# A change to a kernel

A Trainium2 kernel in raw Bass. Each change is traced through the code before it is run; then its result is given, and at the end why.

## The inputs

From the reference program:

~~~python
D_MODEL = 1024
BATCH = 1
SEQ = 256
DEPTH = 1
GRID_W = 64
CTX_LEN = 256
N_HEADS = 6
QK_NOPE_DIM = 128
QK_ROPE_DIM = 64
V_HEAD_DIM = 128
Q_LORA_RANK = 384
KV_LORA_RANK = 256
MLA_WIDTH = N_HEADS * V_HEAD_DIM
FOURIER_GROUPS = 4
FOURIER_GROUP_DIM = 64
FOURIER_WIDTH = FOURIER_GROUPS * FOURIER_GROUP_DIM
MIX_WIDTH = MLA_WIDTH + FOURIER_WIDTH
IN_PROJ_WIDTH = FOURIER_WIDTH + Q_LORA_RANK + KV_LORA_RANK + QK_ROPE_DIM
ROPE_BASE = 10000.0
Q_BLOCK = 128
N_EXPERTS = 32
TOP_K = 4
D_FF = 1024
SWIGLU_LIMIT = 7.0
SWIGLU_ALPHA = 1.702
EXPERT_BLOCK = 128
RMS_EPS = 1e-6
N_MOD = 6
D_A = D_MODEL // 2
GMLP_GROUPS = 4
GMLP_CHUNK = 128
D_B = D_MODEL // 2
CONV_WIDTH = 31
HEAD_DIM = 64
N_HEADS_2 = D_MODEL // 128
D_C = N_HEADS_2 * HEAD_DIM
MOBA_BLOCK = 256
MOBA_TOPK = 3
Q_CHUNK = 128
N_BRANCH = 3
D_BRANCH = 512
W_IN_COLS = 3 * D_A + 3 * D_B + 4 * D_C + N_BRANCH * D_MODEL
ALPHA = (2 * DEPTH) ** 0.25
BETA = (8 * DEPTH) ** -0.25
LN_EPS = 1e-5
DEPTH_3 = 2
N_MOD_3 = 9
def setup_inputs(seed=0):
    out = dict(first_inputs(seed))
    for name, value in second_inputs(seed + 1).items():
        if name != "x":
            out[name + "_2"] = value
    for name, value in third_inputs(seed + 2).items():
        if name != "x":
            out[name + "_3"] = value
    return out
def setup_inputs(seed=0):
    import zlib
    import numpy as np
    out = dict(_drawn_inputs(seed))
    spreads = {}
    factors = {'norm_ffn_post': 2.742,
     'norm_q_lat': 6.343,
     'b_gate': 8.0,
     'b_up': 8.0,
     'b_down': 8.0,
     'mod_b_3': 5.453,
     'norm_g_3': 3.539,
     'pool_scale_3': 6.277,
     'diff_lambda_3': 8.0,
     'diff_subln_g_3': 7.573}
    for name, (base, spread) in spreads.items():
        noise = np.random.default_rng([zlib.crc32(name.encode()), seed]).standard_normal(out[name].shape)
        drawn = base * np.exp(spread * noise) if base else spread * noise
        out[name] = jnp.asarray(drawn.astype(out[name].dtype))
    for name, factor in factors.items():
        out[name] = (out[name] * factor).astype(out[name].dtype)
    return out
~~~

## The kernel

This version passes the check below. Parts that the changes do not touch are left out, as marked.

~~~python
from contextlib import ExitStack, contextmanager
import concourse.bass as bass
import numpy as np
from concourse import mybir
F32 = mybir.dt.float32
F32R = mybir.dt.float32r
I32 = mybir.dt.int32
ALU = mybir.AluOpType
ACT = mybir.ActivationFunctionType
AX = mybir.AxisListType.X
P = 128
D = 1024
SEQ = 256
TT = SEQ // P
KT = D // P
RMS_EPS = 1e-6
LN_EPS = 1e-5
PIECE = 1024
H_MLA, NOPE, ROPE, VDIM = 6, 128, 64, 128
# ... lines 20 to 24 left out
SLOTS = 64
ITEMS = E + SEQ * TOPK // SLOTS
# ... lines 27 to 29 left out
LAYERS, DFF3, MODS3 = 2, 2816, 9
H3, DH3 = 8, 64
# ... lines 32 to 43 left out
class Signal:
    def __init__(self, nc, name, unit=1):
        self.sem, self.unit = nc.alloc_semaphore(name=name), unit
        self.sent, self.seen, self.turn, self.base = 0, {}, 0, 0
    def up(self):
        self.sent += self.unit
        return self.sem, self.unit
    def own(self, back=0):
        return self.sem, self.turn + (self.sent - back * self.unit)
    def next(self, eng, n=1):
        who = eng.engine
        self.seen[who] = self.seen.get(who, self.base) + n * self.unit
        return self.sem, self.turn + self.seen[who]
    def passed(self, eng, n):
        self.next(eng, n)
    def catch_up(self, eng, back=0):
        self.seen[eng.engine] = self.sent - back * self.unit
    def ahead(self, n=1):
        return self.sem, self.base + n * self.unit
@contextmanager
def turns(eng, count, *per_turn):
    with eng.Fori(0, count) as i:
        before = [(s.sent, s.seen.get(eng.engine, s.base)) for s, _ in per_turn]
# ... lines 67 to 69 left out
        for (s, n), (sent, seen) in zip(per_turn, before):
# ... lines 71 to 73 left out
            if dsent:
                s.sent += (count - 1) * n * s.unit
            if dseen:
                s.seen[eng.engine] += (count - 1) * n * s.unit
class Core:
    def __init__(self, ctx, nc, ins, out):
        self.nc, self.ins, self.out, self.ctx = nc, ins, out, ctx
        self.bank = [ctx.enter_context(nc.psum_tensor(f"bank{b}", [P, 512], F32)) for b in range(8)]
# ... lines 82 to 88 stand in the diff
        self.ones = sb("ones", [P, P])
        self.vec, n = {}, 0
        for group in VECTORS:
            for name, rows in group:
                self.vec[name] = n
# ... lines 94 to 98 left out
    def hold(self, name, shape):
        return self.ctx.enter_context(self.nc.sbuf_tensor(name, shape, F32, side="right"))
    def load_root(self, act):
        self.nc.scalar.activation(self.spare_column[:], self.ones[:, 0:1], ACT.Sqrt)
    def warm(self, pe, b, n):
        for _ in range(n):
            self.nc.tensor.matmul(self.bank[b][:, 0:P], self.ones[:], self.ones[:], start=True, stop=True)
    def clear_signals(self):
        self.nc.clear_and_free_semaphores([signal.sem for signal in self.stage_signals])
        self.stage_signals = []
# ... lines 109 to 114 left out
    def column(self, name, at=0, n=1):
        a = self.vec[name] + at
        return self.cols[:, a:a + n]
    def claim(self, pe, b):
        if self.filled[b].sent:
            pe.wait_ge(self.emptied[b].sem, self.filled[b].turn + self.filled[b].sent)
    def read(self, eng, b):
        return self.emptied[b].sem, self.filled[b].turn + self.filled[b].seen[eng.engine]
    def copied(self, pe, *banks):
# ... lines 124 to 131 stand in the diff
            signal.base, signal.seen = signal.sent, {}
        return self
    def __exit__(self, *a):
        return self.ctx.__exit__(*a)
# ... lines 136 to 142 stand in the diff
        return self.sem(name, 16)
    def block(self):
        return self.ctx.enter_context(self.nc.Block())
class RowTiles:
    def __init__(self, core, st, groups, home):
        self.core, self.tiles = core, []
        for group in groups:
            total, first = sum(r for _, r in group), core.vec[group[0][0]]
            for a in range(0, total, P):
                n = len(self.tiles)
                self.tiles.append((home[:, n, :], st.landed(f"rows{n}"), min(P, total - a), first + a, group, a))
    def sync(self, sp):
        for tile, landed, rows, _, group, a in self.tiles:
            r = 0
            if len(group) == 1:
                src = self.core.ins[group[0][0]]
                sp.dma_start(tile[0:rows, :], src[a:a + rows, :]).then_inc(*landed.up())
            else:
                for name, n in group:
                    sp.dma_start(tile[r:r + n, :], self.core.ins[name]).then_inc(*landed.up())
                    r += n
    def tensor(self, pe, b, first, end):
        at = self.tiles[first][3]
        for tile, landed, rows, column, group, _ in self.tiles[first:end]:
            pe.wait_ge(*landed.next(pe, len(group)))
            last = self.core.nc.tensor.transpose(self.core.bank[b][:, column - at:column - at + rows], tile[0:rows, :],
                                                 self.core.ident[0:rows, 0:rows])
        return last
    def columns(self, first, end):
        return self.tiles[first][3], self.tiles[end - 1][3] + self.tiles[end - 1][2]
class Constants:
    def __init__(self, core, st):
        self.core, self.nc, self.ins = core, core.nc, core.ins
        self.rows = RowTiles(core, st, VECTORS[:1], st.sb("rows", [P, 1, P]))
        self.ident_in = st.landed("ident_in")
        self.c_in = st.landed("c_in")
        self.craw = st.sb("craw", [P, len(CONDITIONS), KT])
        self.zeroed, self.conditioned = st.sem("pad_zeroed"), st.sem("conditioned")
# ... lines 181 to 188 left out
    def scalar(self, act):
        nc, core = self.nc, self.core
        act.wait_ge(*self.c_in.next(act, len(CONDITIONS)))
        act.wait_ge(*self.zeroed.next(act))
        for k in range(2):
            nc.scalar.activation(core.cpad[:, :, k], self.craw[:, k, :], ACT.Silu).then_inc(*self.conditioned.up())
        nc.scalar.activation(core.cact[:], self.craw[:, 2, :], ACT.Silu)
    def tensor(self, pe):
        self.core.claim(pe, 5)
        self.rows.tensor(pe, 5, 0, 1).then_inc(*self.core.filled[5].up())
    def vector(self, dve):
        first, end = self.rows.columns(0, 1)
        dve.wait_ge(*self.core.filled[5].next(dve))
        self.nc.vector.tensor_copy(self.core.cols[:, first:end], self.core.bank[5][:, 0:end - first])\
            .then_inc(*self.core.emptied[5].up())
def add_rows(dve, signal, c, src, dst, first=True, before=(None, None), bias=None):
    vec, half, done = dve, PIECE // 2, list(before)
    for j in range(src.shape[1]):
        for h in range(2):
# ... lines 208 to 215 left out
            sent = signal(j, h)
# ... lines 217 to 219 left out
class SideSums:
    def __init__(self, st, w, first, n_pieces, acc, n_turns, slot=None, bias=None):
        self.st, self.rows, self.acc, self.first = st, KT // 2, acc, first
        self.per_turn = n_pieces // n_turns
        self.n_pieces, self.before, self.n_turns = n_pieces, n_pieces % n_turns, n_turns
# ... lines 225 to 229 left out
        self.step = st.sem("side_step")
# ... lines 231 to 236 left out
    def gpsimd(self, pool, ready=None):
# ... lines 238 to 272 left out
class Norm:
    def __init__(self, st, x, hT, scale=None, shift=None, tag="", normalise=False, xn=None,
                 squared=False):
        self.st, self.x, self.hT, self.scale, self.shift = st, x, hT, scale, shift
        self.normalise, self.squared = normalise or scale is not None, squared
# ... lines 278 to 287 left out
    def scalar(self, act):
        self.scalar_rows(act)
        self.scalar_columns(act)
# ... lines 291 to 301 left out
        nc, core = self.st.nc, self.st.core
# ... lines 303 to 315 left out
    def vector(self, dve):
        self.vector_rows(dve)
        self.vector_columns(dve)
    def vector_rows(self, dve):
        vec = self.st.nc.vector
# ... lines 321 to 336 left out
        nc, core = self.st.nc, self.st.core
# ... lines 338 to 350 left out
    def tensor(self, pe, wait=True):
        nc, core = self.st.nc, self.st.core
# ... lines 353 to 369 left out
    def __init__(self, st, banks, row, y, junk):
        self.st, self.banks, self.row, self.y, self.junk = st, banks, row, y, junk
        self.small = st.sb("post_small", [P, 4, TT])
        self.sq = st.sb("post_sq", [P, TT, 2])
        self.squared, self.total, self.root, self.inv, self.added = [st.sem(f"post_{n}") for n in (
            "squared", "total", "root", "inv", "added")]
    def parts(self):
        for t in range(TT):
            for n in range(2):
                yield t, n, self.banks[2 * t + n], slice(n * 512, (n + 1) * 512)
    def scalar(self, act):
        core, run = self.st.core, self.st.nc.scalar.activation
# ... lines 382 to 392 left out
        core, vec, small = self.st.core, self.st.nc.vector, self.small
# ... lines 394 to 406 left out
def squares_of_x(core, act, added, banks):
    for t in range(TT):
        for n in range(2):
            act.wait_ge(*added.next(act))
            core.nc.scalar.activation(core.bank[banks[2 * t + n]][:], core.x[:, t, n * 512:(n + 1) * 512], ACT.Square,
                                      accum_out=core.sq[:, t, n:n + 1])
def mla(core):
    nc, ins = core.nc, core.ins
    tab = ins["tables"]
    with Stage(core, "mla") as st:
# ... lines 417 to 435 left out
        small_in, w_in_in = st.landed("small_in"), [st.landed(f"w_in_in{i}") for i in range(2)]
# ... lines 437 to 500 left out
            def _(pool):
                prep.gpsimd(pool)
                nc.gpsimd.memset(brows[:], 0.0).then_inc(*zeroed.up())
                nc.gpsimd.memset(wf[:], 0.0)
                nc.gpsimd.memset(sums[:], 0.0).then_inc(*sums_zeroed.up())
# ... lines 506 to 557 left out
        with Stage(core, "mla_heads") as s1:
# ... lines 559 to 590 left out
            step = s1.sem("step")
            SC = float(NOPE + ROPE) ** -0.5
# ... lines 593 to 600 left out
            def ready(eng, what):
                b, n = at[what]
                eng.wait_ge(core.filled[b].sem, n)
                return core.bank[b]
# ... lines 605 to 1092 left out
    first = j // ROWS * ROWS * P + j % ROWS
    return slice(first, first + (P - 1) * ROWS + 1, ROWS)
def route(core, item, gatesT, info, first_slot, expert_of, weights_of, n_items, ends_of, weights):
    nc, ins = core.nc, core.ins
# ... lines 1097 to 1101 left out
        w_in, b_in, small_in = st.landed("w_in"), st.landed("b_in"), st.landed("small_in")
        norm = Norm(st, core.x, core.hT, core.mod1[:, 5, :], core.mod1[:, 4, :], squared=True)
# ... lines 1104 to 1113 left out
        step, topped, exped, gated, masked, chosen, listed = [st.sem(n) for n in (
            "step", "topped", "exped", "gated", "masked", "chosen", "listed")]
        logits_copied, x_copied, xs_done = st.sem("logits_copied"), st.sem("x_copied"), st.sem("xs_done")
        by_expert = lambda a: a.rearrange("p t e -> p e t")
        block = st.block()
# ... lines 1119 to 1214 left out
            def then(op, signal=step):
                op.then_inc(*signal.up())
                dve.wait_ge(*signal.own())
# ... lines 1218 to 1289 left out
    def __init__(self, st):
        self.nc, self.ins, self.parts = st.nc, st.core.ins, KT // ROWS
        self.all = st.sb("raw", [P, 3 * self.parts * ROWS * D])
        self.raw = [self.all[:, i * ROWS * D:(i + 1) * ROWS * D].rearrange("p (k n) -> p k n", n=D)
                    for i in range(3 * self.parts)]
        self.landed = [st.sem(f"landed{i}").sem for i in range(3 * self.parts)]
    def load(self, sp, which, m, free=None):
        which = which if not isinstance(which, int) else slice(which, which + 1)
# ... lines 1298 to 1304 left out
def experts_tiled(core, item, y, gatesT, info, first_slot, expert_of, weights_of, n_items, ends_of, weights):
    nc, ins = core.nc, core.ins
    PARTS, C, HALF = KT // ROWS, 512, 64
    PIECES = 3 * PARTS
    raw, landed = weights.raw, weights.landed
    with Stage(core, "tiled") as st:
# ... lines 1311 to 1313 left out
        gate, up, sig, act_s = [st.sb(n, [P, KT * SLOTS]) for n in ("gate", "up", "sig", "act_s")]
# ... lines 1315 to 1319 left out
        LEAST = E
        items = nc.values_load(n_items[0:1, 0:1], min_val=LEAST, max_val=ITEMS)
        sem = lambda n: st.sem(n).sem
        used = [sem(f"used{i}") for i in range(PIECES)]
        g_copied, u_copied, y_copied = [sem(f"{n}_copied") for n in "guy"]
        g_turned, u_turned = sem("g_turned"), sem("u_turned")
        g_taken, u_taken, g_ready, sig_ready, act_ready = [sem(n) for n in (
            "g_taken", "u_taken", "g_ready", "sig_ready", "act_ready")]
# ... lines 1328 to 1330 left out
        own = sem("own")
        OWN = 9
        block = st.block()
# ... lines 1334 to 1372 left out
            def up(e, expert):
                after(pe, u_taken, e)
                product(expert, 1, U, lambda kt: tiles(xs)[:, kt % 4, kt // 4, :])
# ... lines 1376 to 1542 left out
    nc, ins = core.nc, core.ins
# ... lines 1544 to 1551 left out
        weights = core.experts_w
        item = FirstItem(st)
        route(core, item, gatesT, info, first_slot, expert_of, weights_of, n_items, ends_of, weights)
        core.ring = core.hold("ring", [P, 2, 4096])
        core.slot_in = [Signal(nc, f"slot_in{s}", 16) for s in range(2)]
        experts_tiled(core, item, y, gatesT, info, first_slot, expert_of, weights_of, n_items, ends_of, weights)
def second(core):
    nc, ins = core.nc, core.ins
    tab = ins["tables"]
    with Stage(core, "second") as st:
        pT = core.big
        A_U, A_V, A_G, B_VAL, B_GLU, B_G, C_Q, C_K, C_V, C_G, MERGE = range(0, 44, 4)
# ... lines 1564 to 1568 left out
        ring = core.ring
# ... lines 1570 to 1593 left out
        norm = Norm(st, core.x, core.hT)
# ... lines 1595 to 1599 left out
        SC = DH2 ** -0.5
        block = st.block()
# ... lines 1602 to 1767 left out
        def _(pool):
            side.gpsimd(pool)
            nc.gpsimd.memset(glu[:, :, 0:CONV - 1], 0.0).then_inc(*S["padded"].up())
# ... lines 1771 to 1800 left out
            run(glu[:, :, 0:SEQ], tiles(B_GLU), ACT.Square).then_inc(*S["squared"].up())
# ... lines 1802 to 1821 left out
        def _(dve):
            bank, vec, step = core.bank, nc.vector, S["step"]
            def then(op, signal=step):
                op.then_inc(*signal.up())
                dve.wait_ge(*signal.own())
# ... lines 1827 to 1946 left out
            for n in range(3):
                for q in range(4):
                    b = 4 + q
                    gate, mixed = tiles(MERGE + 8 * n + 2 * q, 2), mixedT[:, 2 * q:2 * q + 2, :]
# ... lines 1951 to 1980 left out
class FfnWeights:
    F = 256
    def __init__(self, core):
        flat = core.big[:].rearrange("p a b -> p (a b)")
        self.ins = core.ins
        self.wgu = flat[:, 0:8192].rearrange("p (s m k n) -> p s m k n", s=2, m=2, k=KT)
        self.wd = flat[:, 8192:12288].rearrange("p (s f n) -> p s f n", s=2, f=2)
        self.spare = flat[:, 12288:16384]
        self.gu_in = [Signal(core.nc, f"gu_in{s}", 16) for s in range(2)]
        self.wd_in = [Signal(core.nc, f"wd_in{s}", 16) for s in range(2)]
    @staticmethod
    def slots(layer, which):
        return (0, 1) if which == 0 else (1, 0)
    def load_gu(self, sp, layer, which, s, at):
        w_gu = self.ins["ffn_w_gu_3"][layer, which].rearrange("(k p) n -> p k n", p=P)
        for m in range(2):
            sp.dma_start(self.wgu[:, s, m], w_gu[:, :, at(m * DFF3)]).then_inc(*self.gu_in[s].up())
# ... lines 1998 to 2000 left out
    def step(self, n):
        return lambda o: slice(o + n * self.F, o + (n + 1) * self.F)
# ... lines 2003 to 2006 left out
class Seven:
    ORDER = ("p1", "p2", "p4", "p5", "p6", "p7", "p3")
    HALF = KT // 2
    def __init__(self, st, hT, turned, sums):
        self.st, self.nc, self.hT, self.t, self.s = st, st.nc, hT, turned, sums
        self.t_ready, self.summed, self.p1_ready = [st.sem(n) for n in ("t_ready", "summed", "p1_ready")]
        self.step = st.sem("seven_step")
    def vector_tokens(self, dve):
        core, half = self.st.core, self.HALF
# ... lines 2016 to 2027 left out
    def vector_weights(self, dve, w):
        half, s = self.HALF, self.s
# ... lines 2030 to 2037 left out
    def tensor(self, pe, w, first):
        core, half, t, s, hT = self.st.core, self.HALF, self.t, self.s, self.hT
        block = lambda f, r: lambda m, k: w[:, m, half * r + k, f * P:(f + 1) * P]
# ... lines 2041 to 2047 left out
        for i, name in enumerate(self.ORDER):
# ... lines 2049 to 2053 left out
            if name in sums:
                pe.wait_ge(*self.summed.next(pe, sums[name]))
            left, right = factors[name]
# ... lines 2057 to 2065 left out
    def scalar(self, act, out):
        core = self.st.core
        act.wait_ge(*core.filled[4].next(act))
        self.nc.scalar.activation(out[:, 0, :, 0:P], core.bank[4][:, 0:2 * P].rearrange("p (m n) -> p m n", m=2),
                                  ACT.Copy).then_inc(*self.p1_ready.up())
    def vector(self, dve, out, u):
        core, vec, step = self.st.core, self.nc.vector, self.step
        p = {name: core.bank[4 + i // 2][:, (i % 2) * 2 * P:(i % 2 + 1) * 2 * P].rearrange("p (m n) -> p m n", m=2)
             for i, name in enumerate(self.ORDER)}
        c11, c12, c21, c22 = out[:, 0, :, 0:P], out[:, 0, :, P:], out[:, 1, :, 0:P], out[:, 1, :, P:]
        u2, u3, u4 = [u[:, i] for i in range(3)]
# ... lines 2077 to 2079 left out
        dve.wait_ge(*self.p1_ready.next(dve))
        dve.wait_ge(*core.filled[6].next(dve))
        op(u2, c11, p["p6"]).then_inc(*step.up())
        op(c11, c11, p["p2"]).then_inc(*core.emptied[4].up())
        dve.wait_ge(*step.own())
        op(u3, u2, p["p7"]).then_inc(*core.emptied[6].up())
        op(u4, u2, p["p5"]).then_inc(*step.up())
        dve.wait_ge(*core.read(dve, 6))
        op(c22, u3, p["p5"])
        op(c21, u3, p["p4"], ALU.subtract).then_inc(*core.emptied[5].up())
        dve.wait_ge(*core.filled[7].next(dve))
        dve.wait_ge(*step.own())
        op(c12, u4, p["p3"]).then_inc(*core.emptied[7].up())
    def turn_vector(self, core):
        return [*[(core.filled[b], 2) for b in range(4, 8)], *[(core.emptied[b], 2) for b in range(4, 8)],
                (self.step, 4), (self.p1_ready, 2), (self.summed, 8)]
def ffn(core, layer, which, scale, shift, gate, beside=None, following=None, early=None, finish=()):
    nc, ins = core.nc, core.ins
    F = FfnWeights.F
    steps = DFF3 // F
# ... lines 2100 to 2106 stand in the diff
        norm = Norm(st, core.x, core.hT, scale, shift,
                    xn=weights.spare[:, 0:TT * D].rearrange("p (t n) -> p t n", t=TT), squared=True)
        sums_of_weights = st.sb("sums_of_weights", [P, 4 * KT * P])[:] if beside else core.ring[:, 0, :]
        seven = Seven(st, core.hT, weights.spare[:, TT * D:].rearrange("p (i k n) -> p i k n", i=4, n=P),
                      sums_of_weights.rearrange("p (i m k n) -> p i m k n", i=4, m=2, n=P))
        wd_used, silu_ready, act_ready, step, added = [st.sem(n) for n in (
            "wd_used", "silu_ready", "act_ready", "step", "added")]
        n_turns = (steps - 3) // 2
# ... lines 2115 to 2118 left out
        pool_row_in, raw_gate, gate_done = st.landed("pool_row_in"), st.sem("raw_gate"), st.sem("gate_done")
# ... lines 2120 to 2122 left out
        block = st.block()
# ... lines 2124 to 2135 left out
        def _(sp):
            if early:
                early(sp)
            def load(s, at, to=(layer, which), down_used=None):
                sp.wait_ge(*core.filled[7].next(sp))
                weights.load_gu(sp, *to, s, at)
                sp.wait_ge(*(down_used or wd_used.next(sp)))
# ... lines 2143 to 2152 left out
        def _(pe):
            bank = core.bank
            norm.tensor(pe, wait=False)
            def up(s, first=False):
                pe.wait_ge(*gu_in[s].next(pe, 2))
                seven.tensor(pe, wgu[:, s], first)
            def down(s, start=False, stop=False):
# ... lines 2160 to 2174 left out
            seen_by_pe = [x.seen.get(pe.engine, 0) for x in gu_in]
# ... lines 2176 to 2219 left out
        def _(act):
            norm.scalar(act)
            def silus(again=True):
                if again:
                    act.wait_ge(*act_ready.next(act))
                seven.scalar(act, gu)
                act.wait_ge(*core.emptied[7].next(act))
                nc.scalar.activation(gu[:, :, 0, :], gu[:, :, 0, :], ACT.Silu).then_inc(*silu_ready.up())
# ... lines 2228 to 2237 left out
            for i, (part, _, gate_row, own) in enumerate(finish):
# ... lines 2239 to 2242 left out
                for h in range(2):
                    act.wait_ge(*core.filled[b_of(n)].next(act))
                    nc.scalar.activation(gate_row[:, h * 512:(h + 1) * 512], core.bank[b_of(n)][:], ACT.Copy,
                                         scale=1.0 if part == 1 else 0.5).then_inc(*core.emptied[b_of(n)].up())
                    if own is not None:
                        act.wait_ge(*core.read(act, b_of(n)))
# ... lines 2249 to 2253 left out
        def _(dve):
            vec = nc.vector
            def weight_sums(s):
                dve.wait_ge(*gu_in[s].next(dve, 2))
                seven.vector_weights(dve, wgu[:, s])
            def products(s, following_sums=None, again=True):
                if again:
                    dve.wait_ge(*act_ready.own())
# ... lines 2262 to 2264 left out
                dve.wait_ge(*silu_ready.next(dve))
                vec.tensor_tensor(actT[:, s], gu[:, :, 0, :], gu[:, :, 1, :], ALU.mult).then_inc(*act_ready.up())
# ... lines 2267 to 2285 left out
            for part, to, *_ in finish:
                b = b_of(n)
                columns = core.bank[b][:].rearrange("p (j q h r) -> p q r h j", j=4, q=2, h=2)
                by_half = lambda a: a.rearrange("p (h j) -> p h j", h=2)
                dve.wait_ge(*core.filled[b].next(dve))
                vec.tensor_copy(by_half(core.mod3[:, to, 2 * part, :]), columns[:, 0, 0]).then_inc(*step.up())
                vec.scalar_tensor_tensor(by_half(core.mod3[:, to, 2 * part + 1, :]), columns[:, 1, 0], 1.0,
                                         by_half(core.column("norm_g_3", (to * 3 + part) * KT, KT)), ALU.add, ALU.mult)\
# ... lines 2294 to 2299 stand in the diff
        for n in range(2):
            b, o = banks[2 * t + n], slice(n * 512, (n + 1) * 512)
            dve.wait_ge(*core.filled[b].next(dve))
            vec.tensor_tensor(junk[:, t, o], core.bank[b][:], gate[:, o], ALU.mult).then_inc(*core.emptied[b].up())
            dve.wait_ge(*core.read(dve, b))
            vec.tensor_tensor(core.x[:, t, o], core.x[:, t, o], junk[:, t, o], ALU.add).then_inc(*added.up())
class PoolTables:
    def __init__(self, core, st):
        self.core, self.ins = core, core.ins
        G = len(WINDOWS)
        self.means, self.means_in = st.sb("pool_means", [P, TT, G, SEQ]), st.landed("means_in")
# ... lines 2311 to 2314 left out
def pool_mixer(core, tables_of_pool, scale, shift, gate):
    nc, ins = core.nc, core.ins
    G = len(WINDOWS)
    with Stage(core, "pool") as st:
# ... lines 2319 to 2322 left out
        norm = Norm(st, core.x, dT, scale, shift, squared=True)
        w_in, sums_in = st.landed("w_in"), st.landed("sums_in")
        shift_ready, added = st.sem("shift_ready"), st.sem("added")
        block = st.block()
        @block.sync
        def _(sp):
            table = lambda name, n: ins["tables"][:, AT[name]:AT[name] + n]
            sp.dma_start(mean_sums[:], table("mean_sums", G * SEQ).rearrange("p (g n) -> p g n", g=G))\
                .then_inc(*sums_in.up())
            sp.dma_start(pw[:], ins["pool_w_3"].rearrange("g (k p) n -> p g k n", p=P)).then_inc(*w_in.up())
        @block.scalar
        def _(act):
            norm.scalar_rows(act)
            squares_of_x(core, act, added, range(4))
        @block.tensor
        def _(pe):
# ... lines 2339 to 2341 left out
            pe.wait_ge(*norm.normed.next(pe, TT))
# ... lines 2343 to 2364 left out
        def _(dve):
# ... lines 2366 to 2368 left out
            for j in range(KT):
                b = 4 + j // 2
                if j % 2 == 0:
                    for i in (j, j + 1):
                        vec.tensor_scalar(shifted[:, i, :], mean_sums[:, j // 2, :], shift[:, i:i + 1], None, ALU.mult)\
                            .then_inc(*shift_ready.up())
                    dve.wait_ge(*shift_ready.own())
                    dve.wait_ge(*core.filled[b].next(dve))
                op = vec.scalar_tensor_tensor(dT[:, j, :], core.bank[b][:, j % 2 * SEQ:(j % 2 + 1) * SEQ],
                                              scale[:, j:j + 1], shifted[:, j, :], ALU.mult, ALU.add)
# ... lines 2379 to 2392 stand in the diff
        turn = st.sb("turn", [P, P])
        rot = st.sb("rot", [P, 2, SEQ])
        prob = [ring[:, 2048 + 1024 * i:3072 + 1024 * i].rearrange("p (t c n) -> p t c n", t=TT, c=2) for i in range(2)]
        probT = [ring[:, 4096 + 512 * i:4608 + 512 * i].rearrange("p (t n) -> p t n", t=TT) for i in range(2)]
        lamrow = st.sb("lamrow", [P, 4, DH3])
        lam = st.sb("lam", [P, 8])
        soft = st.sb("soft", [P, 4, H3 * TT * 2])
        ostat = st.sb("ostat", [P, 4, TT * H3])
        subln = st.sb("subln", [P, 1])
        norm = Norm(st, core.x, core.hT, scale, shift, xn=ring[:, 5120:7168].rearrange("p (t n) -> p t n", t=TT),
# ... lines 2403 to 2409 stand in the diff
        OUT, OUT_TURNED = (0, 1, 2, 7), (2, 7, 3, 4)
        def of_heads(i, first, end):
            return ostat[:, i, :].rearrange("p (t h) -> p t h", t=TT)[:, :, first:end]
        block = st.block()
        w = ins["diff_w_qkv_3"].rearrange("(k p) n -> p k n", p=P)
        @block.sync
        def _(sp):
            for i, name in enumerate(("cos3", "sin3")):
                sp.dma_start(cs[:, i, :], ins["tables"][:, AT[name]:AT[name] + SEQ]).then_inc(*small_in.up())
            sp.dma_start(turn[:], ins["tables"][:, AT["turn3"]:AT["turn3"] + P]).then_inc(*small_in.up())
# ... lines 2420 to 2426 stand in the diff
        @block.tensor
# ... lines 2428 to 2446 stand in the diff
                    last = nc.tensor.matmul(bank[TURNED][:, f * SEQ:(f + 1) * SEQ], turn[:], qk[:, 2 * h + f, :],
                                            start=True, stop=True)
                last.then_inc(*core.filled[TURNED].up())
            def value(t, n):
                core.claim(pe, VALUE)
                for k in range(KT):
                    last = nc.tensor.matmul(bank[VALUE][:], core.hT[:, k, t * P:(t + 1) * P],
# ... lines 2454 to 2615 left out
            def then(op, signal=step):
                op.then_inc(*signal.up())
                dve.wait_ge(*signal.own())
# ... lines 2619 to 2707 left out
def final_norm(core, gain, gain_in):
    nc = core.nc
    with Stage(core, "final") as st:
# ... lines 2711 to 2714 left out
        block = st.block()
        @block.sync
        def _(sp):
            for t in range(TT):
                sp.wait_ge(*done.next(sp))
                sp.dma_start(core.out[:, t, :], y[:, t, :]).then_inc(*stored.up())
            sp.wait_ge(*stored.next(sp, TT))
        @block.scalar
        def _(act):
            act.wait_ge(*total.next(act))
            nc.scalar.activation(small[:, 2:2 + TT], small[:, 0:TT], ACT.Sqrt, scale=1.0 / D).then_inc(*root.up())
# ... lines 2726 to 2737 left out
def third(core):
    w = core.ins["mod_w_3"]
    with Stage(core, "third") as st:
        core.gate3 += [st.sb(f"gate{n}", [P, D]) for n in (1, 2, 3)]
        part = lambda layer, n: (core.mod3[:, layer, 2 * n + 1, :], core.mod3[:, layer, 2 * n, :], core.gate3[n][:])
        b_row = lambda layer: core.ins["mod_b_3_row"][layer * MODS3 * D:(layer + 1) * MODS3 * D]
        with Stage(core, "pool_tables") as s1:
            tables_of_pool = PoolTables(core, s1)
            with Stage(core, "layer0") as s0:
                sums = s0.sb("sums", [P, 6 * PIECE])
                ffn(core, 0, 0, *part(0, 0), (w[0], 3, 6, sums, b_row(0)), following=(0, 1),
                    early=tables_of_pool.load,
                    finish=[(1, 0, core.gate3[1], core.ins["pool_scale_3"]), (2, 0, core.gate3[2], None)])
            pool_mixer(core, tables_of_pool, *part(0, 1))
        last_gate = core.gate3[2]
        with Stage(core, "layer1") as s0:
            sums = s0.sb("sums", [P, MODS3 * PIECE])
            core.gate3[2] = core.gate3[3]
# ... lines 2756 to 2772 stand in the diff
    with Stage(core, "store") as st:
        stored = st.landed("stored")
        block = st.block()
        @block.sync
        def _(sp):
            sp.dma_start(core.out, core.x[:]).then_inc(*stored.up())
            sp.wait_ge(*stored.next(sp))
def first(core):
    nc, ins = core.nc, core.ins
    with Stage(core, "first") as st:
        core.mod1, core.gate1 = st.sb("mod1", [P, 6, KT]), st.sb("gate1", [P, 2, D])
        core.cpad = st.sb("cpad", [P, KT, 32])
        core.experts_w = ExpertWeights(st)
# ... lines 2786 to 2789 left out
        core = Core(ctx, nc, ins, out)
# ... lines 2791 to 2800 left out
def tables():
    t = {}
    t["ident"] = np.eye(P)
    grid_w, half = 64, ROPE // 2
# ... lines 2805 to 2819 left out
    scale = 1.0 / np.sqrt(SEQ * 64)
# ... lines 2821 to 2826 left out
    first, last = [np.stack([np.clip(n + o * w // 2, 0, SEQ) for w in WINDOWS]) for o in (-1, 1)]
# ... lines 2828 to 2866 left out
    arrays, ins = {}, {}
# ... lines 2868 to 2870 left out
    for name, shape in LAYOUT.items():
# ... lines 2872 to 2884 left out
~~~

## The check

Each version is built for the chip and then run in the instruction-level simulator with its race detector on. The run must end, and the outputs must be finite and agree with the reference within bounds. A version can fail by a data race, a semaphore race, a deadlock, NaN or inf, wrong values, a read of memory that it has not written, or a refusal by the build. The simulator fills memory that was never written with NaN and refuses most reads of bytes that still belong to an earlier tile.

## Change 1, to the kernel above

~~~diff
--- before.py
+++ after.py
@@ -82,7 +82,7 @@
         self.filled = [Signal(nc, f"filled{b}") for b in range(8)]
         self.emptied = [Signal(nc, f"emptied{b}") for b in range(8)]
         sb = lambda name, shape: ctx.enter_context(nc.sbuf_tensor(name, shape, F32))
-        self.stage_signals = []
+        self.stage_signals, self.family_signals = [], {}
         self.x = sb("x", [P, TT, D])
         self.hT = sb("hT", [P, KT, SEQ])
         self.ident = sb("ident", [P, P])
@@ -124,8 +124,8 @@
         for b in banks:
             pe.wait_ge(self.emptied[b].sem, self.filled[b].turn + self.filled[b].sent)
 class Stage:
-    def __init__(self, core, name):
-        self.core, self.nc, self.name, self.ctx = core, core.nc, name, ExitStack()
+    def __init__(self, core, name, family=None):
+        self.core, self.nc, self.name, self.ctx, self.family = core, core.nc, name, ExitStack(), family
     def __enter__(self):
         self.ctx.__enter__()
         for signal in self.core.filled + self.core.emptied:
@@ -136,7 +136,13 @@
     def sb(self, name, shape, dtype=F32):
         return self.ctx.enter_context(self.nc.sbuf_tensor(f"{self.name}_{name}", shape, dtype))
     def sem(self, name, unit=1):
+        if self.family is not None and name in self.core.family_signals:
+            signal = self.core.family_signals[name]
+            signal.base, signal.seen = signal.sent, {}
+            return signal
         signal = Signal(self.nc, f"{self.name}_{name}", unit)
+        if self.family is not None:
+            self.core.family_signals[name] = signal
         self.core.stage_signals.append(signal)
         return signal
     def landed(self, name):
@@ -2100,7 +2106,7 @@
     weights = core.ffn_weights
     wgu, wd, gu_in, wd_in = weights.wgu, weights.wd, weights.gu_in, weights.wd_in
     A, B = weights.slots(layer, which)
-    with Stage(core, f"ffn{layer}{which}") as st:
+    with Stage(core, f"ffn{layer}{which}", "ffn") as st:
         actT = st.sb("actT", [P, 2, 2, SEQ])
         gu = st.sb("gu", [P, 2, 2, SEQ])
         u = st.sb("u", [P, 3, 2, P])[:] if beside else core.ring[:, 1, 0:6 * P].rearrange("p (i m n) -> p i m n", i=3, m=2)
@@ -2294,6 +2300,239 @@
                     .then_inc(*core.emptied[b].up())
                 n += 1
             residual(core, dve, gate, norm.xn, added)
+class SevenDown:
+    STRASSEN = 9
+    BANK = {"p1": 0, "p2": 1, "p3": 2, "p4": 3, "p5": 4, "p6": 5, "p7": 6}
+    OUT = (7, 0, 1, 5)
+    def __init__(self, st, act, slots, landed, of_act, of_weights, scratch):
+        self.st, self.nc, self.act, self.slots, self.landed = st, st.nc, act, slots, landed
+        self.s, self.t, self.scratch = of_act, of_weights, scratch
+        self.combined, self.used = st.sem("down_combined"), st.sem("down_used")
+        self.p1_copied, self.step = st.sem("down_p1_copied"), st.sem("down_step")
+        self.steps = act.shape[1]
+    def parts(self, n):
+        a = lambda f, t: self.act[:, n, f, t * P:(t + 1) * P]
+        b = lambda f, h: self.slots[n][:, f, h * 512:(h + 1) * 512]
+        return a, b
+    def combine(self, dve, n):
+        a, b = self.parts(n)
+        s, t = [self.s[:, n % 2, i] for i in range(4)], [self.t[:, n % 2, i] for i in range(4)]
+        op = lambda o, x, y, f=ALU.subtract: self.nc.vector.tensor_tensor(o, x, y, f)
+        def then(x):
+            x.then_inc(*self.step.up())
+            dve.wait_ge(*self.step.own())
+        if n >= 2:
+            dve.wait_ge(*self.used.next(dve))
+        op(s[2], a(0, 0), a(0, 1))
+        then(op(s[0], a(0, 1), a(1, 1), ALU.add))
+        then(op(s[1], s[0], a(0, 0)))
+        op(s[3], a(1, 0), s[1])
+        dve.wait_ge(*self.landed[n].next(dve))
+        op(t[2], b(1, 1), b(0, 1))
+        then(op(t[0], b(0, 1), b(0, 0)))
+        then(op(t[1], b(1, 1), t[0]))
+        op(t[3], t[1], b(1, 0)).then_inc(*self.combined.up())
+    def tensor(self, pe, n):
+        core, bank = self.st.core, self.st.core.bank
+        a, b = self.parts(n)
+        s, t = [self.s[:, n % 2, i] for i in range(4)], [self.t[:, n % 2, i] for i in range(4)]
+        pe.wait_ge(*self.landed[n].next(pe))
+        for name, left, right in (("p1", a(0, 0), b(0, 0)), ("p2", a(1, 0), b(1, 0)), ("p6", s[1], t[1]),
+                                  ("p7", s[2], t[2]), ("p5", s[0], t[0]), ("p4", a(1, 1), t[3]), ("p3", s[3], b(1, 1))):
+            if name == "p6":
+                pe.wait_ge(*self.combined.next(pe))
+            at = self.BANK[name]
+            if n == 0:
+                core.claim(pe, at)
+            last = self.nc.tensor.matmul(bank[at][:], left, right, start=n == 0, stop=n == self.STRASSEN - 1)
+            if n == self.STRASSEN - 1:
+                last.then_inc(*core.filled[at].up())
+        if n < self.STRASSEN - 1:
+            last.then_inc(*self.used.up())
+    def tensor_rest(self, pe):
+        core = self.st.core
+        rest = range(self.STRASSEN, self.steps)
+        for n in rest:
+            pe.wait_ge(*self.landed[n].next(pe))
+        for i, at in enumerate(self.OUT):
+            t, h = i // 2, i % 2
+            core.claim(pe, at)
+            for n in rest:
+                a, b = self.parts(n)
+                for f in range(2):
+                    last = self.nc.tensor.matmul(core.bank[at][:], a(f, t), b(f, h), start=n == rest[0] and f == 0,
+                                                 stop=n == rest[-1] and f == 1)
+            last.then_inc(*core.filled[at].up())
+    def scalar(self, act):
+        core = self.st.core
+        act.wait_ge(*core.filled[self.BANK["p1"]].next(act))
+        self.nc.scalar.activation(self.scratch[:, 0, :], core.bank[self.BANK["p1"]][:], ACT.Copy)\
+            .then_inc(*core.emptied[self.BANK["p1"]].up())
+    def vector(self, dve, gate):
+        core, vec = self.st.core, self.nc.vector
+        p = {name: core.bank[b][:] for name, b in self.BANK.items()}
+        e1, u2, u3, u4, c11, c12, c21, c22 = [self.scratch[:, i, :] for i in range(8)]
+        def op(o, x, name, f=ALU.add, free=False):
+            x = vec.tensor_tensor(o, x, p[name], f)
+            x.then_inc(*(core.emptied[self.BANK[name]] if free else self.step).up())
+        def ready(name):
+            dve.wait_ge(*core.filled[self.BANK[name]].next(dve))
+        core.filled[self.BANK["p1"]].passed(dve, 1)
+        dve.wait_ge(*core.emptied[self.BANK["p1"]].ahead(2))
+        ready("p2")
+        op(c11, e1, "p2", free=True)
+        ready("p6")
+        op(u2, e1, "p6", free=True)
+        ready("p7")
+        dve.wait_ge(*core.read(dve, self.BANK["p6"]))
+        op(u3, u2, "p7", free=True)
+        ready("p5")
+        op(u4, u2, "p5")
+        dve.wait_ge(*core.read(dve, self.BANK["p7"]))
+        op(c22, u3, "p5", free=True)
+        ready("p4")
+        op(c21, u3, "p4", ALU.subtract, free=True)
+        ready("p3")
+        dve.wait_ge(*self.step.own())
+        op(c12, u4, "p3", free=True)
+        dve.wait_ge(*core.read(dve, self.BANK["p3"]))
+        for i, c in enumerate((c11, c12, c21, c22)):
+            vec.tensor_tensor(c, c, gate[:, i % 2 * 512:(i % 2 + 1) * 512], ALU.mult).then_inc(*self.step.up())
+        for i, c in enumerate((c11, c12, c21, c22)):
+            t, o = i // 2, slice(i % 2 * 512, (i % 2 + 1) * 512)
+            dve.wait_ge(*self.step.own(3) if i == 0 else self.step.own())
+            vec.tensor_tensor(core.x[:, t, o], core.x[:, t, o], c, ALU.add).then_inc(*self.step.up())
+        dve.wait_ge(*self.step.own())
+def ffn_late(core, layer, which, scale, shift, gate, early):
+    nc, ins = core.nc, core.ins
+    F = FfnWeights.F
+    steps = DFF3 // F
+    weights = core.ffn_weights
+    wgu, wd, gu_in = weights.wgu, weights.wd, weights.gu_in
+    A, B = weights.slots(layer, which)
+    with Stage(core, f"ffn{layer}{which}", "ffn") as st:
+        act_all = st.sb("act", [P, steps, 2, SEQ])
+        gu = st.sb("gu", [P, 2, 2, SEQ])
+        of_weights = st.sb("of_weights", [P, 2, 4, 512])
+        ring = core.ring[:].rearrange("p s n -> p (s n)")
+        u = ring[:, 4096:4096 + 6 * P].rearrange("p (i m n) -> p i m n", i=3, m=2)
+        of_act = ring[:, 4864:4864 + 8 * P].rearrange("p (s i n) -> p s i n", s=2, i=4)
+        norm = Norm(st, core.x, core.hT, scale, shift,
+                    xn=weights.spare[:, 0:TT * D].rearrange("p (t n) -> p t n", t=TT), squared=True)
+        seven = Seven(st, core.hT, weights.spare[:, TT * D:].rearrange("p (i k n) -> p i k n", i=4, n=P),
+                      core.ring[:, 0, :].rearrange("p (i m k n) -> p i m k n", i=4, m=2, n=P))
+        half = lambda s, i: wgu[:, s].rearrange("p m k n -> p (m k n)")[:, i * 2048:(i + 1) * 2048]\
+            .rearrange("p (f n) -> p f n", f=2)
+        in_spare = lambda i: weights.spare[:, i * 2048:(i + 1) * 2048].rearrange("p (f n) -> p f n", f=2)
+        homes = [wd[:, A], wd[:, B], in_spare(0), half(B, 0), half(B, 1), half(A, 0), half(A, 1), wd[:, A], wd[:, B],
+                 in_spare(0), in_spare(1)]
+        wd_in = [weights.wd_in[A], weights.wd_in[B], *[st.landed(f"wd_in{n}") for n in (2, 3, 4, 5, 6)]]
+        wd_in += [wd_in[0], wd_in[1], wd_in[2], st.landed("wd_in10")]
+        down = SevenDown(st, act_all, homes, wd_in, of_act, of_weights,
+                         core.ring[:, 0, :].rearrange("p (i n) -> p i n", n=512))
+        silu_ready, act_ready, added = [st.sem(n) for n in ("silu_ready", "act_ready", "added")]
+        n_turns = (steps - 3) // 2
+        block = st.block()
+        @block.sync
+        def _(sp):
+            early(sp)
+            def load_gu(s, at):
+                sp.wait_ge(*core.filled[7].next(sp))
+                weights.load_gu(sp, layer, which, s, at)
+            def load_down(n):
+                sp.dma_start(homes[n], ins["ffn_w_down_3"][layer, which][n * F:(n + 1) * F, :]
+                             .rearrange("(f p) n -> p f n", p=P)).then_inc(*wd_in[n].up())
+            sp.wait_ge(*core.filled[3].ahead(1))
+            load_down(2)
+            with turns(sp, n_turns, *[(x, 2) for x in gu_in], (core.filled[7], 2)) as i:
+                for n, s in enumerate((A, B)):
+                    load_gu(s, lambda o: bass.ds(i * (2 * F) + (2 * F + n * F + o), F))
+            load_gu(A, weights.step(steps - 1))
+            for n in (3, 5):
+                sp.wait_ge(*core.filled[7].next(sp))
+                load_down(n)
+                load_down(n + 1)
+            load_down(10)
+            for n in (7, 8, 9):
+                sp.wait_ge(*down.used.next(sp))
+                load_down(n)
+        @block.tensor
+        def _(pe):
+            norm.tensor(pe, wait=False)
+            def up(s, first=False):
+                pe.wait_ge(*gu_in[s].next(pe, 2))
+                seven.tensor(pe, wgu[:, s], first)
+            seen_by_pe = [x.seen.get(pe.engine, 0) for x in gu_in]
+            up(A, True)
+            up(B)
+            with turns(pe, n_turns, *[(x, 2) for x in gu_in], *[(core.filled[b], 2) for b in range(4, 8)],
+                       (seven.summed, 8)):
+                up(A)
+                up(B)
+            up(A)
+            for n in range(SevenDown.STRASSEN):
+                pe.wait_ge(*act_ready.next(pe))
+                down.tensor(pe, n)
+            pe.wait_ge(*act_ready.next(pe, steps - SevenDown.STRASSEN))
+            down.tensor_rest(pe)
+            core.copied(pe, 6)
+            core.warm(pe, 6, 9)
+            for x, count in zip(gu_in, seen_by_pe):
+                x.seen[nc.vector.engine] = count
+            for x in weights.wd_in:
+                x.seen[nc.vector.engine] = x.seen[pe.engine] - 16
+        @block.scalar
+        def _(act):
+            norm.scalar(act)
+            def silus(again=True):
+                if again:
+                    act.wait_ge(*act_ready.next(act))
+                seven.scalar(act, gu)
+                act.wait_ge(*core.emptied[7].next(act))
+                nc.scalar.activation(gu[:, :, 0, :], gu[:, :, 0, :], ACT.Silu).then_inc(*silu_ready.up())
+            silus(False)
+            silus()
+            with turns(act, n_turns, (core.filled[4], 2), (core.emptied[7], 2), (silu_ready, 2), (act_ready, 2),
+                       (seven.p1_ready, 2)):
+                silus()
+                silus()
+            silus()
+            down.scalar(act)
+            core.load_root(act)
+            for b in (5, 7):
+                core.filled[b].passed(act, 1)
+            squares_of_x(core, act, added, SevenDown.OUT)
+        @block.vector
+        def _(dve):
+            vec = nc.vector
+            def weight_sums(s):
+                dve.wait_ge(*gu_in[s].next(dve, 2))
+                seven.vector_weights(dve, wgu[:, s])
+            def products(out, following_sums=None, again=True):
+                if again:
+                    dve.wait_ge(*act_ready.own())
+                seven.vector(dve, gu, u)
+                if following_sums is not None:
+                    weight_sums(following_sums)
+                dve.wait_ge(*silu_ready.next(dve))
+                vec.tensor_tensor(out, gu[:, :, 0, :], gu[:, :, 1, :], ALU.mult).then_inc(*act_ready.up())
+            norm.vector(dve)
+            seven.vector_tokens(dve)
+            weight_sums(A)
+            products(act_all[:, 0], B, False)
+            products(act_all[:, 1], A)
+            pairs = act_all[:].rearrange("p s f n -> p (s f) n")
+            with turns(dve, n_turns, *seven.turn_vector(core), *[(x, 2) for x in gu_in], (silu_ready, 2),
+                       (act_ready, 2)) as i:
+                for n, other in enumerate((B, A)):
+                    products(pairs[:, bass.ds(i * 4 + (4 + 2 * n), 2), :], other)
+            down.combine(dve, 0)
+            products(act_all[:, steps - 1])
+            for n in range(1, SevenDown.STRASSEN):
+                down.combine(dve, n)
+            down.vector(dve, gate)
+            residual(core, dve, gate, core.hT[:].rearrange("p k n -> p (k n)").rearrange("p (t n) -> p t n", t=TT), added,
+                     SevenDown.OUT)
 def residual(core, dve, gate, junk, added, banks=range(4)):
     vec = core.nc.vector
     for t in range(TT):
@@ -2379,14 +2618,15 @@
                 if j % 2:
                     op.then_inc(*core.emptied[b].up())
             residual(core, dve, gate, norm.xn, added)
-def diff_attention(core, wqk, qk_in, scale, shift, gate):
+def diff_attention(core, first_qk, qk_in, scale, shift, gate):
     nc, ins = core.nc, core.ins
     SC = DH3 ** -0.5
     with Stage(core, "diff") as st:
         wv = core.big[:].rearrange("p a b -> p (a b)")[:, 0:8192].rearrange("p (k n) -> p k n", k=KT)
         ring = core.ring[:].rearrange("p s n -> p (s n)")
-        w_o = wqk[:, 0:4, :].rearrange("p a b -> p (a b)").rearrange("p (k n) -> p k n", n=D)
-        junk = wqk[:, 4, :].rearrange("p (t n) -> p t n", t=TT)
+        wqk = [first_qk, st.sb("second_qk", [P, KT, 2, 512])]
+        w_o = first_qk[:].rearrange("p k i n -> p (k i n)").rearrange("p (k n) -> p k n", n=D)
+        junk = wqk[1][:, 0:2].rearrange("p k i n -> p (k i) n").rearrange("p (t h) n -> p t (h n)", t=TT)
         qk = core.ffn_weights.spare.rearrange("p (f n) -> p f n", n=SEQ)
         v = ring[:, 0:2048].rearrange("p (t n) -> p t n", t=TT)
         cs = st.sb("cs", [P, 2, SEQ])
@@ -2403,7 +2643,7 @@
                     squared=True)
         o = norm.xn
         oT = core.hT
-        v_in, o_in, small_in = [st.landed(n) for n in ("v_in", "o_in", "small_in")]
+        v_in, o_in, small_in, second_in = [st.landed(n) for n in ("v_in", "o_in", "small_in", "second_in")]
         S = {n: st.sem(n) for n in ("turned", "lam_sum", "lam_exp", "neg_top", "prob_ready", "o_taken", "o_sq",
                                        "o_mean", "o_root", "o_ready", "step", "added", "exped")}
         TURNED, SCORE, PROB, HEAD, VALUE = 2, 3, 5, 6, 7
@@ -2420,7 +2660,9 @@
             sp.dma_start(lamrow[:].rearrange("p a b -> p (a b)"), ins["diff_lambda_3"].partition_broadcast(P))\
                 .then_inc(*small_in.up())
             sp.dma_start(wv, w[:, :, 2 * D:]).then_inc(*v_in.up())
-            sp.wait_ge(*core.filled[1].ahead(1 + H3 // 2))
+            for i in range(2):
+                sp.dma_start(wqk[1][:, :, i, :], w[:, :, i * D + 512:(i + 1) * D]).then_inc(*second_in.up())
+            sp.wait_ge(*core.filled[1].ahead(1 + H3 // 4))
             sp.dma_start(w_o, ins["diff_w_o_3"].rearrange("(k p) n -> p k n", p=P)).then_inc(*o_in.up())
             sp.wait_ge(*core.filled[VALUE].ahead(2 * TT))
             core.ffn_weights.first_steps(sp, 1, 1)
@@ -2428,19 +2670,21 @@
         def _(pe):
             bank = core.bank
             norm.tensor(pe, wait=False)
-            pe.wait_ge(*qk_in.next(pe))
-            pe.wait_ge(*small_in.next(pe, 4))
+            pe.wait_ge(*qk_in.next(pe, 2))
             def project(h):
                 core.claim(pe, h % 2)
+                if h == H3 // 2:
+                    pe.wait_ge(*second_in.next(pe, 2))
                 for f in range(2):
                     for k in range(KT):
-                        a = (f * KT + h) * P
                         if h == f == 0 and k % 2 == 0:
                             core.copied(pe, k // 2)
-                        last = nc.tensor.matmul(bank[h % 2][:, f * SEQ:(f + 1) * SEQ], wqk[:, k, a:a + P],
+                        last = nc.tensor.matmul(bank[h % 2][:, f * SEQ:(f + 1) * SEQ], wqk[h // 4][:, k, f, h % 4 * P:(h % 4 + 1) * P],
                                                 core.hT[:, k, :], start=k == 0, stop=k == KT - 1)
                 last.then_inc(*core.filled[h % 2].up())
             def turned(h):
+                if h == 0:
+                    pe.wait_ge(*small_in.next(pe, 4))
                 core.copied(pe, h % 2)
                 core.claim(pe, TURNED)
                 for f in range(2):
@@ -2756,17 +3000,18 @@
             ffn(core, 0, 1, *part(0, 2)[0:2], last_gate[:], (w[1], 0, MODS3, sums, b_row(1)), following=(1, 0),
                 finish=[(n, 1, core.gate3[n], None) for n in range(3)])
         with Stage(core, "diff_weights") as s0:
-            wqk = s0.sb("wqk", [P, KT, 2 * D])
+            first_qk = s0.sb("first_qk", [P, KT, 2, 512])
             qk_in = s0.landed("qk_in")
             def load_qk(sp):
-                sp.dma_start(wqk[:], core.ins["diff_w_qkv_3"].rearrange("(k p) n -> p k n", p=P)[:, :, 0:2 * D])\
-                    .then_inc(*qk_in.up())
-            ffn(core, 1, 0, *part(1, 0), early=load_qk)
-            diff_attention(core, wqk, qk_in, *part(1, 1))
+                for i in range(2):
+                    sp.dma_start(first_qk[:, :, i, :], core.ins["diff_w_qkv_3"].rearrange("(k p) n -> p k n", p=P)
+                                 [:, :, i * D:i * D + 512]).then_inc(*qk_in.up())
+            ffn_late(core, 1, 0, *part(1, 0), early=load_qk)
+            diff_attention(core, first_qk, qk_in, *part(1, 1))
         gain, gain_in = st.sb("final_gain", [P, D]), st.landed("final_gain_in")
         def load_gain(sp):
             sp.dma_start(gain[:], core.ins["final_g_3"].partition_broadcast(P)).then_inc(*gain_in.up())
-        ffn(core, 1, 1, *part(1, 2), early=load_gain)
+        ffn_late(core, 1, 1, *part(1, 2), early=load_gain)
         final_norm(core, gain, gain_in)
 def store(core):
     nc = core.nc
~~~

### Trace

1. Hunks in order.
 - `Core`: adds `family_signals`.
 - `Stage`: takes a `family`; `sem` reuses a signal of the same name with `base = sent` and `seen` emptied.
 - `ffn`: its stage joins family "ffn".
 - `SevenDown`: down products in banks 0 to 6, outputs in banks 7, 0, 1, 5; semaphores `down_combined`, `down_used`, `down_p1_copied`, `down_step`.
 - `ffn_late`: buffers `act` [P,11,2,256], `gu`, `of_weights` [P,2,4,512]; parts of `ring`; eleven homes for down weights; `weights.wd_in` for pieces 0, 1, 7, 8.
 - `diff_attention`: qk weights split into `first_qk` and `second_qk`, with `second_in`.
 - `third`: `load_qk` in two DMAs; both layer-1 calls use `ffn_late`.

2. Family reuse. On re-entry, `signal.base, signal.seen = signal.sent, {}`, and `next` starts from `self.base`, so a first wait asks for base + unit. `own` uses `turn + sent`, which is also cumulative. `clear_signals` does not empty `family_signals`. Is a freed semaphore reused? The ffn stages all lie in `third`, whose printed body calls no `clear_signals` between them. The calls elsewhere are left out, but printed ffn calls all fall inside `third`. Nothing is found here.

3. Space around the layer-1 first ffn. Old `wqk` is 8*2048*4 = 65536 bytes and new `first_qk` is 8*2*512*4 = 32768. `act` is 11*2*256*4 = 22528 against 4096 for `actT`, and `of_weights` adds 2*4*512*4 = 16384. Net growth is -32768 + 18432 + 16384 = 2048 bytes. The total cannot be formed. In `diff`, 32768 + 32768 equals the old 65536.

4. Up-weight loads. `steps` = 11 and `n_turns` = 4. The first turn loads steps 2 and 3 after `filled[7]` counts 1 and 2; the middle turn i=2 loads steps 6 and 7 after counts 5 and 6; the last turn loads 8 and 9 after 7 and 8; step 10 goes to slot A after count 9, when step 8 has finished. `ORDER` puts p3 last, in bank 7, and the Trainium skill (tensor engine page) states that matmuls complete in program order. So count n covers every product of step n-1. DVE's sums of a slot precede the last of those products, because PE waits on `summed`. This closes.

5. Down-weight homes. Piece 2 goes to `spare[:, 0:2048]`, which is `norm.xn`, after `core.filled[3].ahead(1)`; the norm's transpose lines are left out, but `core.copied(pe, k // 2)` in the attention shows banks 0 to 3 holding its output. Pieces 3 and 4 go into slot B after count 10 (step 9 done). Pieces 5 and 6 go into slot A, and piece 10 into the turned tokens, after count 11 (step 10 done). Pieces 7, 8, 9 wait `down.used` counts 1, 2, 3, so products 0, 1, 2 have released wd[A], wd[B], spare(0). The homes close.

6. Activation indices. Pairs index `i*4 + 4 + 2n`: first trip 4 and 6 (steps 2, 3), last trip i=3 gives 16 and 18 (steps 8, 9). Operands are [P,2,256] on both sides. Legal and in bounds, since step 10 ends at row 22.

7. Counts on `weights.wd_in`. These signals are made in `FfnWeights`, not by a stage, so their bases are not reset. `wd_in` in `ffn_late` is A, B, 2, 3, 4, 5, 6, A, B, 2, 10. Thus signal A serves pieces 0 and 7, and signal B serves pieces 1 and 8. Let S be A's value before the preload of piece 0. The preload is left out; the homes and PE's first wait require that it brings piece 0 with 16, giving S+16. `load_down(7)` brings S+32.

8. PE on A. `pe.wait_ge(*self.landed[n].next(pe))` asks for S+16 at n=0 and S+32 at n=7. Both are right. After the nine Strassen trips `seen[pe]` is S+32. `tensor_rest` waits for pieces 9 and 10 only, touching neither A nor B.

9. DVE on A. Where does DVE's count start? The line after the PE work is `x.seen[nc.vector.engine] = x.seen[pe.engine] - 16`, which gives S+16. The PE block precedes the DVE block, so this value is in place when DVE's code is made. But DVE has waits for the same two pieces: `for n in range(1, SevenDown.STRASSEN)` after `combine(dve, 0)` covers n = 0 to 8, including 0 and 7. Its start must be S, that is, PE's final value less 32. The neighbouring line for `gu_in` restores the saved entry value instead, so it does not share this offset.

10. First trip by hand. `combine(dve, 0)` executes `dve.wait_ge(*self.landed[0].next(dve))`, asking for S+16+16 = S+32. Only S+16 has arrived. Who brings the rest? `load_down(7)`, behind `sp.wait_ge(*down.used.next(sp))`. `used` first rises on the last matmul of `down.tensor(pe, 0)`, which issues p1, p2, and then at p6 stops on `pe.wait_ge(*self.combined.next(pe))`. `combined` first rises at the end of `combine(dve, 0)`, after the blocked wait. The cycle is DVE -> SP -> PE -> DVE.

11. Can anything else raise A? Within this stage SP issues on A only in `load_down(7)`: `load_down(0)` is never called, and the loads for the following ffn are in later blocks. Could a two-DMA preload rescue the offset? A preload of 32 would make S+32 reachable, but then PE's n=0 wait at S+16 would not cover both DMAs, and the DMA page requires the full count. The single-DMA `load_down`, with one `next(pe)` per piece, fits one 16-unit increment. B has the same shift: `combine(1)` would ask for piece 8, which waits `used` count 2.

12. Does the machine reach this point? PE's ups need bank releases by DVE's `seven.vector` and its weight sums, which precede `combine(0)`. SP reaches `load_down(7)` after `filled[7]` count 11, which PE supplies in the last `up(A)`: its banks were emptied in the products of step 9, and its weight sums were made there. So all three engines arrive at the cycle on every schedule.

13. Remaining places. Even past combine(0), combine(7) would ask for S+48, which nothing in the stage supplies. For bank 0, `emptied[0].ahead(2)` counts the norm copy and ACT's copy, which fits. `of_act` ends at ring column 5888 of 8192. In attention, `second_in.next(pe, 2)` matches two DMAs and `filled[1].ahead(1 + H3 // 4)` is base+3: norm, h=1, h=3, so `first_qk` is free for `w_o`. `junk` lies in `wqk[1]`, used after projection by its role, its readers being left out.

14. Weighing. The certain fault is the DVE start count on `weights.wd_in`, 16 too high, in the first `ffn_late`. It makes DVE wait for a load that needs DVE's own result. The unprinted preload leaves a small doubt. The forecast is a deadlock.

Verdict before the run: it deadlocks (chance of passing: 6 in 100).

### Result

The version deadlocked.

~~~text
DeadlockException: Deadlock detected!
simulate(): machine quiescent with 21 timeline(s) still parked — deadlock:
  core 0 I-6468: parked on SemWait { wait: SyncWait { sync_type: semaphore, id: 166, ant_name: Some("ffn10_down_used"), wait_mode: sem_ge_imm, wait_value: Some(1), wait_reg: None }, receive_overhead_ns: 0 }
  core 0 I-6874: parked on SemWait { wait: SyncWait { sync_type: semaphore, id: 165, ant_name: Some("ffn10_down_combined"), wait_mode: sem_ge_imm, wait_value: Some(1), wait_reg: None }, receive_overhead_ns: 12 }
  core 0 I-7051: parked on SemWait { wait: SyncWait { sync_type: semaphore, id: 115, ant_name: Some("emptied7"), wait_mode: sem_ge_imm, wait_value: Some(61), wait_reg: None }, receive_overhead_ns: 8 }
  core 0 I-7257: parked on SemWait { wait: SyncWait { sync_type: semaphore, id: 118, ant_name: Some("wd_in0"), wait_mode: sem_ge_imm, wait_value: Some(208), wait_reg: None }, receive_overhead_ns: 7 }
[cut]
~~~

## Trying a fix

Step 9 found it: `wd_in0` is parked at 208, which is S+32 with S = 176, while piece 0 brings 192. `ffn10_down_combined` and `ffn10_down_used`, both at 1, close step 10's cycle. Each signal serves two pieces, so the offset must be 32.

~~~diff
--- before.py
+++ after.py
@@ -2481,5 +2481,5 @@
                 x.seen[nc.vector.engine] = count
             for x in weights.wd_in:
-                x.seen[nc.vector.engine] = x.seen[pe.engine] - 16
+                x.seen[nc.vector.engine] = x.seen[pe.engine] - 32
         @block.scalar
         def _(act):
~~~

DVE now starts at 176, asks for 192 at piece 0 and 208 at piece 7, and pieces 1 and 8 follow alike on the other signal. SP's reload then follows DVE's first combine. No space changes. The remaining risk is a fault hidden behind the deadlock, in the down products, the attention's split weights or the second `ffn_late`, partly resting on left-out lines; the printed counts there agree. Chance of passing: 85 in 100.

The patched version passed the check.

The run confirms the offset of 32 for both signals and for both `ffn_late` calls, and no second fault that the check finds lay behind the deadlock; the patched version was not run on a chip. The patch cures the fault, adds no wait and gives up nothing of the change. The constant holds only while PE waits twice per stage on each of the two signals.

## Why change 1 failed

The rule comes from the code: `next` asks for the engine's stored `seen` plus one unit, so a start value copied from another engine must be taken back by as many units as that engine has counted in the stage. Before the change layer 1 ran `ffn`, whose printed DVE lines wait on `gu_in` and never on `weights.wd_in`; likely no DVE count of those signals mattered there.

The cycle consists of real semaphore waits in the instruction streams, so a chip would hang too (not run).

The trace in hindsight. The forecast was right, by the true cause. Steps 9 and 10 decided it, and they hold: the parked values show that the very first combine blocks. Step 8 rested on an inference about the left-out preload, namely one increment of 16 for piece 0; the pass of the patched version, whose DVE asks for entry + 16, supports it. The further fault in step 13, `combine(7)` asking for entry + 48, comes from the same offset and is absent from the patched version. Step 3 could not form the space total; the build reached simulation, so space was sufficient.

To carry over. When a signal's expected count is copied from one engine to another by a fixed offset, recount how many units the first engine's waits took on that signal in the stage; one wait can take more than one. A signal that serves two pieces within the stage turns an offset of one piece into two.
